# A change to a kernel

A Trainium2 kernel in Tile. Each change is traced through the code before it is run; then its result is given, and at the end why.

## The inputs

From the reference program:

~~~python
D_MODEL = 1024
BATCH = 1
SEQ = 256
DEPTH = 2
CTX_LEN = 256
GRID_W = 64
DA_HEADS = 6
DA_DIM = 32
DA_VDIM = 2 * DA_DIM
MLA_HEADS = 6
MLA_NOPE = 64
MLA_ROPE = 32
MLA_VDIM = 64
MLA_Q_RANK = 256
MLA_KV_RANK = 128
RET_HEADS = 4
RET_DIM = 64
RET_CHUNK = 128
DA_WIDTH = DA_HEADS * DA_VDIM
MLA_WIDTH = MLA_HEADS * MLA_VDIM
RET_WIDTH = RET_HEADS * RET_DIM
MIX_WIDTH = DA_WIDTH + MLA_WIDTH + RET_WIDTH
IN_SPLIT_SIZES = (DA_HEADS * 2 * DA_DIM, DA_HEADS * 2 * DA_DIM, DA_HEADS * DA_VDIM,
                  MLA_Q_RANK, MLA_KV_RANK, MLA_ROPE,
                  RET_WIDTH, RET_WIDTH, RET_WIDTH, RET_WIDTH)
IN_COLS = sum(IN_SPLIT_SIZES)
ATTN_ROT_DIM = 32
ROPE_BASE = 10000.0
Q_BLOCK = 128
N_EXPERTS = 16
N_GROUPS = 4
EXPERTS_PER_GROUP = N_EXPERTS // N_GROUPS
TOPK_GROUP = 1
TOP_K = 2
D_EXPERT = 512
ROUTED_SCALE = 1.0
N_MOD = 6
ALPHA = (2 * DEPTH) ** 0.25
BETA = (8 * DEPTH) ** -0.25
LN_EPS = 1e-5
RMS_EPS = 1e-6
~~~

The reference program's inputs, by name, type and shape:

~~~text
x: float32 [1, 256, 1024]
c: float32 [1, 1024]
ctx: float32 [1, 256, 1024]
c_ctx: float32 [1024]
w_ada: float32 [2, 1024, 6144]
b_ada: float32 [2, 6144]
w_in: float32 [2, 1024, 2592]
da_lambda: float32 [2, 4, 32]
da_subln: float32 [2, 64]
mla_q_norm: float32 [2, 256]
mla_w_uq: float32 [2, 256, 576]
mla_kv_norm: float32 [2, 128]
mla_w_ukv: float32 [2, 128, 768]
ret_decay_f: float32 [2, 4]
ret_decay_b: float32 [2, 4]
w_out: float32 [2, 1024, 1024]
ln1_g: float32 [2, 1024]
ln1_b: float32 [2, 1024]
router_w: float32 [1024, 16]
router_b: float32 [16]
exp_w1: float32 [2, 16, 1024, 512]
exp_w3: float32 [2, 16, 1024, 512]
exp_w2: float32 [2, 16, 512, 1024]
ln2_g: float32 [2, 1024]
ln2_b: float32 [2, 1024]
~~~

## The kernel

This version passes the check below. Parts that the changes do not touch are left out, as marked.

~~~python
import math
from contextlib import ExitStack
import numpy as np
import concourse.bass as bass
import concourse.tile as tile
from concourse import mybir
F32 = mybir.dt.float32
F32R = mybir.dt.float32r
BF = mybir.dt.bfloat16
I32 = mybir.dt.int32
AF = mybir.ActivationFunctionType
ALU = mybir.AluOpType
AX = mybir.AxisListType
PS = bass.MemoryType.PSUM
DRAM = bass.MemoryType.DRAM
DEPTH = 2
ALPHA = float((2 * DEPTH) ** 0.25)
# ... lines 18 to 21 left out
BIG = 8192.0
# ... lines 23 to 36 left out
PLANS = ([_one(14), _one(15), _two(6, 13, 96), _one(0), _one(1), _two(7, 12, 96), _one(2), _two(8, 11, 64), _one(3),
          _two(9, 10, 64), _one(4), _one(5)],
         [_two(15, 14, 64), _two(0, 13, 96), _two(1, 12, 96)] + [_two(j - 1, 14 - j, 64) for j in range(3, 8)])
CST = {}
PRM = {}
BRO = {}
def _columns(table, parts):
    off = 0
    for name, n in parts:
        table[name] = (off, n)
        off += n
    return off
# ... lines 49 to 55 stand in the diff
NBRO = _columns(BRO, [("dec", 16), ("lam", 256), ("rb", 16)])
def _constants():
    f = np.float32
    t = np.zeros((128, NCST), f)
    def put(name, a):
        o, n = CST[name]
        t[:, o:o + n] = np.asarray(a, f).reshape(-1, n) if np.ndim(a) > 1 else a
    i = np.arange(128)
    put("ident", np.eye(128))
    put("dpos", np.maximum(i[None, :] - i[:, None], 0))
    put("dneg", np.maximum(i[:, None] - i[None, :], 0))
    put("cp1", np.tile(i + 1, (128, 1)))
    put("cm", np.tile(128 - i, (128, 1)))
    put("iota", np.tile(i, (128, 1)))
    put("blk", (i[:, None] // 64 == i[None, :] // 64) / 64.0)
    tok = np.arange(256)
    r, c = (tok // 64).astype(f), (tok % 64).astype(f)
    for rot, cn, sn in ((32, "C2d", "S2d"), (64, "C2r", "S2r")):
        n = rot // 4
        fr = (f(10000.0) ** (-np.arange(n, dtype=f) / f(n))).astype(f)
        ang = np.concatenate([r[:, None] * fr, c[:, None] * fr], -1).astype(f)
        cos = np.repeat(np.cos(ang), 2, axis=1)
        sin = np.stack([-np.sin(ang), np.sin(ang)], -1).reshape(256, rot)
        put(cn, cos.reshape(2, 128, rot).transpose(1, 0, 2).reshape(128, 2 * rot))
        put(sn, sin.reshape(2, 128, rot).transpose(1, 0, 2).reshape(128, 2 * rot))
    put("p", i[:, None])
    put("rp", 127 - i[:, None])
    put("eidx", np.tile(np.arange(16), (128, 1)))
    put("xdesc", np.tile(48 - np.arange(48), (128, 1)))
    put("half", np.repeat(np.eye(2), 64, axis=0) / 64.0)
    key = np.tile(15 - np.arange(16), (128, 1))
    key[:, 0], key[:, 1] = -16384, -32768
    put("keya", key)
    slots = np.array([s for plan in PLANS for s in sum(plan, [])])
    ranks, lows, caps = slots.T
# ... lines 91 to 96 stand in the diff
        self.nc, self.aps, self.widths = nc, aps, widths
        self.next = 0
        self.used = 0
        self.tiles = {}
        self.ring_of = {}
        self.rings = []
        self.known = len(aps)
        self.load_of = {}
        self.rooms = []
    def add_ring(self, pool, bufs, tag, limit, halves=False, most=None):
        self.rings.append({"pool": pool, "free": bufs, "bufs": bufs, "tag": tag, "limit": limit, "halves": halves})
        self.pump(most)
# ... lines 109 to 111 left out
    def drop_ring(self):
        r = self.rings.pop()
        assert r["free"] == r["bufs"], (r["free"], r["bufs"])
    def pump(self, most=None, after=None):
        end = min(len(self.aps), self.known) if most is None else min(len(self.aps), self.known, self.next + most)
        while self.next < end:
# ... lines 118 to 126 left out
            if r is None:
                t = self.rooms.pop(0)
                parts = [t[:, 0:1024], t[:, 1024:2048]]
            elif r["halves"]:
# ... lines 131 to 134 left out
            if after is not None:
                self.nc.scalar.copy(parts[0][:, 0:1], after)
            src = self.aps[n]
            if isinstance(src, tuple):
# ... lines 139 to 143 left out
                self.tiles[n] = parts
            else:
                self.tiles[n] = t[:, :self.widths[n]]
                load = self.nc.sync.dma_start(self.tiles[n], src() if callable(src) else src)
# ... lines 148 to 150 left out
    def take(self):
        n = self.used
        self.used += 1
        return self.tiles[n]
    def done(self, n=None):
        n = self.used - 1 if n is None else n
        self.tiles.pop(n)
        r = self.ring_of.pop(n)
# ... lines 159 to 161 left out
class Engine:
    def __init__(self, eng, total, key):
        self._eng, self._total, self._key = eng, total, key
    def __getattr__(self, name):
        f = getattr(self._eng, name)
        def call(*args, **kw):
            n = 0
            for a in list(args) + list(kw.values()):
                if isinstance(a, bass.AP) or hasattr(a, "shape"):
                    n = max(n, int(np.prod(a.shape[1:])))
# ... lines 172 to 174 left out
def build(tc, x_in, ctx_in, wada, win, wout, wexp, wqkv, rw, prm_in, bro_in, lnr, cst_in, out, dbg=None):
# ... lines 176 to 178 left out
    V, A = Engine(nc.vector, load, "V"), Engine(nc.scalar, load, "A")
    G, T, S = nc.gpsimd, nc.tensor, nc.sync
# ... lines 181 to 194 left out
        for n, (_, w) in enumerate(CHUNKS):
# ... lines 196 to 216 left out
    def want_exp(l):
        def by_columns(s, c, n):
            w = weights(l, s, c)
            def half():
# ... lines 221 to 269 left out
    ring = es.enter_context(tc.tile_pool(name="ring", bufs=1))
    hlp = es.enter_context(tc.tile_pool(name="hlp", bufs=4))
    ps = es.enter_context(tc.tile_pool(name="ps", bufs=2, space=PS))
    dr = es.enter_context(tc.tile_pool(name="dr", bufs=1, space=DRAM))
    RA, RB = 3, ((4, 3), (3, 6))
# ... lines 275 to 284 left out
    nc.scalar.dma_start(bro, bass.AP(tensor=bro_in.tensor, offset=bro_in.offset, ap=[[0, 128], [1, NBRO]]))
    def C(name):
        o, n = CST[name]
        return cst[:, o:o + n]
# ... lines 289 to 294 left out
    ident = C("ident")
# ... lines 296 to 305 left out
    def copy(out, in_, eng=None):
        if eng is None:
            n = int(np.prod(out.shape[1:]))
            eng = "A" if load["A"] + n / 1.2 + 170 < load["V"] + n / 0.96 + 70 else "V"
        if eng == "A":
            A.copy(out, in_)
        else:
            V.tensor_copy(out, in_)
# ... lines 314 to 321 left out
    def split(raw, n, pool=None, tags=("wh", "wl"), sub=None, high=None, into=None):
        h, lo = into() if into else ((pool or hlp).tile([128, 1024], F32R, tag=t, name=t) for t in tags)
        if high is None:
            A.copy(h[:, :n], raw)
# ... lines 326 to 329 left out
    def split_win(w, sub=(None, None), into=None, parts=((0, 1), (2, 3))):
        pieces = {}
        for half, qs in enumerate(parts):
            raw = ws.take()
            for n, q in enumerate(qs):
                pieces[q] = split(raw[:, 2 * n * w:2 * n * w + 2 * w], 2 * w, sub=sub[half], into=(into or {}).get(q))
            ws.done()
        return pieces
    def mm3(o, lh, ll, rh, rl, start, stop):
        T.matmul(o, lhsT=lh, rhs=rh, start=start, stop=False, skip_group_check=True)
        T.matmul(o, lhsT=lh, rhs=rl, start=False, stop=False, skip_group_check=True)
        T.matmul(o, lhsT=ll, rhs=rh, start=False, stop=stop, skip_group_check=True)
# ... lines 342 to 351 left out
    def scalars(pool):
# ... lines 353 to 357 left out
        V.tensor_scalar(tri_b, C("dpos"), 0.0, None, op0=ALU.is_gt)
# ... lines 359 to 365 left out
        V.tensor_scalar(ueq, t2, 1.0, None, op0=ALU.is_equal)
        V.scalar_tensor_tensor(t2, t2, -1.0, ueq, op0=ALU.add, op1=ALU.add)
# ... lines 368 to 372 left out
        V.tensor_scalar_min(tm, tm, 0.0)
        V.tensor_sub(lg, tm, t3)
        bl = B("lam").rearrange("p (l a b d) -> p l a b d", l=2, a=2, b=2)
        V.tensor_mul(lamv, bl[:, :, :, 0], bl[:, :, :, 1])
        V.reduce_sum(lams.rearrange("p (l a) -> p l a", l=2), lamv, axis=AX.X)
        A.activation(lams, lams, AF.Exp)
        for l in range(2):
            V.tensor_sub(nlam[:, l:l + 1], lams[:, 2 * l + 1:2 * l + 2], lams[:, 2 * l:2 * l + 1])
            V.tensor_scalar_add(nlam[:, l:l + 1], nlam[:, l:l + 1], -LAM_INIT[l])
            V.tensor_scalar_mul(gsub[:, l:l + 1], R("subln")[:, l:l + 1], 1.0 - LAM_INIT[l])
    modT = [cp.tile([128, 6, 8, 2], F32, name=f"modT{l}") for l in range(2)]
    hsc = cp.tile([128, 2, 8, 2], F32, name="hsc")
# ... lines 385 to 390 stand in the diff
            def run():
                if k == 0:
                    box["o"] = acc()
                w = ws.take()
                for c in range(4):
                    T.matmul(box["o"][32 * c:32 * c + 32, :], lhsT=sc32[:, k, :], rhs=w[:, 512 * c:512 * c + 512],
                             start=(k == 0), stop=(k == 7), skip_group_check=True)
                ws.done()
            return run
        def fin():
            rows = pool.tile([128, 512], F32, tag=tag, name="modrows", bufs=bufs)
            copy(rows, box["o"])
            tp = tpb()
            for q in range(4):
                T.transpose(tp[:, 128 * q:128 * q + 128], rows[:, 128 * q:128 * q + 128], ident)
            v = tp.rearrange("p (q c r) -> p q c r", q=4, c=4)
            for c2 in range(2):
                for c1 in range(2):
                    m = 2 * g + c2
                    b = R("bada")[:, 48 * l + 8 * m + 4 * c1:48 * l + 8 * m + 4 * c1 + 4]
                    V.tensor_tensor(modT[l][:, m, 4 * c1:4 * c1 + 4, :], v[:, :, 2 * c2 + c1, 0:2],
                                    b.unsqueeze(2).to_broadcast([128, 4, 2]), op=ALU.add)
# ... lines 413 to 416 left out
    def first_ada(g, pool):
        o = acc()
        for c in range(2):
            w = ws.take()
            for k in range(4):
                T.matmul(o[32 * k:32 * k + 32, :], lhsT=sc32[:, 4 * c + k, :], rhs=w[:, 512 * k:512 * k + 512],
                         start=(c == 0), stop=(c == 1), skip_group_check=True)
            ws.done()
        rows = pool.tile([128, 512], F32, tag="w5", name="modrows", bufs=3)
        copy(rows, o)
        tp = tpb()
        for q in range(4):
            T.transpose(tp[:, 128 * q:128 * q + 128], rows[:, 128 * q:128 * q + 128], ident)
        m = pool.tile([128, 4, 2], F32, tag="m4", name="m4", bufs=2)
        V.reduce_sum(m, tp.rearrange("p (q c r) -> p q r c", q=4, c=4)[:, :, 0:2, :], axis=AX.X)
        for n in range(2):
            V.tensor_tensor(hsc[:, 1 - n, 2 * g:2 * g + 2, :], m[:, 2 * n:2 * n + 2, :],
                            bias0[:, n, 2 * g:2 * g + 2].unsqueeze(2).to_broadcast([128, 2, 2]), op=ALU.add)
    def gains(name, l):
        return R(name).rearrange("p (l k) -> p l k", l=2)[:, l]
    def post_mods(l):
        m = modT[l]
        rt = cp.tile([128, 4, 2, 8], F32, tag="rt", name="rt")
        for s in range(2):
            V.tensor_copy(rt[:, 0, s, :], m[:, 2, :, s])
            V.tensor_copy(rt[:, 3, s, :], m[:, 5, :, s])
            V.scalar_tensor_tensor(rt[:, 1, s, :], m[:, 4, :, s], 1.0, gains("ln1g", l), op0=ALU.add, op1=ALU.mult)
            V.scalar_tensor_tensor(rt[:, 2, s, :], m[:, 4, :, s], 1.0, gains("ln1b", l), op0=ALU.add, op1=ALU.mult)
            V.tensor_add(rt[:, 2, s, :], rt[:, 2, s, :], m[:, 3, :, s])
        tp = tpb()
        T.transpose(tp[0:64, 0:128], rt.rearrange("p a s k -> p (a s k)"), ident)
        rr = cp.tile([64, 128], F32, tag="rr", name="rr")
        copy(rr, tp[0:64, 0:128])
        nc.scalar.dma_start(rowd[l], rr)
        rows_of[l], rt_of[l] = rr, rt
    def h_scales(l):
        m = modT[l]
        for s in range(2):
            V.scalar_tensor_tensor(hsc[:, 0, :, s], m[:, 1, :, s], 1.0, gains("ln2g", l - 1), op0=ALU.add, op1=ALU.mult)
            V.scalar_tensor_tensor(hsc[:, 1, :, s], m[:, 1, :, s], 1.0, gains("ln2b", l - 1), op0=ALU.add, op1=ALU.mult)
            V.tensor_add(hsc[:, 1, :, s], hsc[:, 1, :, s], m[:, 0, :, s])
    def row(dst, l, a, s):
        src = rowd[l][(a * 2 + s) * 8:(a * 2 + s) * 8 + 8, :]
        nc.scalar.dma_start(dst, bass.AP(tensor=src.tensor, offset=src.offset, ap=[[0, 128], [1, 1024]]))
    def spread(dst, src, q0, scale=1.0):
        K = src.shape[0]
        for n in range(2):
            tp = tpb()
            for k in range(4):
                q = q0 + 4 * n + k
                T.matmul(tp[:, 128 * k:128 * k + 128], lhsT=ident[0:K, q:q + 1].to_broadcast([K, 128]), rhs=src,
                         start=True, stop=True, skip_group_check=True)
            d = dst[:, 512 * n:512 * n + 512]
            if scale == 1.0:
                copy(d, tp)
            else:
                A.activation(d, tp, AF.Copy, scale=scale)
    def lnrow(dst, which, l, queue=None):
        src = lnr[which, l]
        (queue or nc.scalar).dma_start(dst, bass.AP(tensor=src.tensor, offset=src.offset, ap=[[0, 128], [1, 1024]]))
    class Norm:
        def __init__(self, pool, n, bufs=2):
# ... lines 479 to 482 left out
        def half(self, t, j, r):
# ... lines 484 to 541 left out
    def attention(l, mx, at, hH, hL, ready=(), head=None):
        last = l == DEPTH - 1
        NT = 2 if last else 4
        W = NT * 128
        tiles = range(NT)
# ... lines 547 to 586 left out
                KK = [hlp.tile([128, 2, 512], F32R, tag="wh", name="KK") for _ in range(2)]
# ... lines 588 to 668 left out
        def first_stacks():
            prepare, turn = stack_steps(0)
            n0 = len(turn)
            more = stack_steps(1)
# ... lines 673 to 870 left out
        dx = hlp.tile([128, 2, 512], F32, tag="wh", name="dx")
# ... lines 872 to 889 left out
        for dst, src, c0 in ((rkT, zkv, 0), (rqT, zqg, 0), (gT, zqg, 256)):
# ... lines 891 to 940 left out
        for p_ in range(2):
            o = acc()
            for i in tiles:
                oc = o[:, 128 * i:128 * i + 128]
# ... lines 945 to 1005 left out
    def second_norm(l, pool):
        xT, x2 = x1t["T"][:, 0], x1t["t"]
        g = pool.tile([128, 512], F32, tag="w5", name="g2", bufs=3)
        for n, name in enumerate(("ln2g", "ln2b")):
            V.tensor_copy(g[:, 8 * n:8 * n + 8], gains(name, l))
        for k in range(8):
            V.tensor_scalar(xT[:, k], xT[:, k], g[:, k:k + 1], g[:, 8 + k:9 + k], op0=ALU.mult, op1=ALU.add)
        for i in range(2):
            for n in range(2):
                tp = tpb()
                for k in range(4):
                    T.transpose(tp[:, 128 * k:128 * k + 128], xT[:, 4 * n + k, 128 * i:128 * i + 128], ident)
                copy(x2[:, i, 512 * n:512 * n + 512], tp)
    mixer = Mix(0)
    at_stack = ExitStack()
    at = at_stack.enter_context(tc.tile_pool(name="at0", bufs=1, side="right"))
# ... lines 1022 to 1041 left out
    for l in range(DEPTH):
        last = l == DEPTH - 1
        NT = 2 if last else 4
        W = NT * 128
        tiles = range(NT)
        ns = 1 if last else 2
# ... lines 1048 to 1052 left out
        mH, mL = mixer.pair("m", W)
        pieces = []
        def wout_half(pool, tags):
            for half in range(2):
                raw = ws.take()
                for q in range(2):
                    pieces.append(split(raw[:, 1024 * q:1024 * q + 1024], 1024, pool, tags, V if pool else G, high=None if pool else G))
                ws.done()
        wout_half(None, ("wh", "wl"))
        by_time = (0, 1, 2, 6, 7, 3, 4, 5)
        for b in by_time:
            copy(mH[:, b, :], mix[:, b, :])
            V.tensor_sub(low(mL, b)[:, 0], mix[:, b, :], mH[:, b, :].bitcast(F32))
        at_stack.close()
        hps = ExitStack()
# ... lines 1068 to 1074 stand in the diff
            A.copy(h, raw)
            c = 1024 - PF
            V.tensor_tensor(lo[:, :c], raw[:, :c], h[:, :c].bitcast(F32), op=ALU.subtract)
            G.tensor_tensor(lo[:, c:], raw[:, c:], h[:, c:].bitcast(F32), op=ALU.subtract)
            return h, lo
        def wsplits():
            raw = ws.take()
            r = [wsplit(raw[:, 1024 * q:1024 * q + 1024]) for q in range(2)]
            ws.done()
            return r
        first_splits = []
        lns = ExitStack()
        lnp = lns.enter_context(tc.tile_pool(name=f"lnp{l}", bufs=1))
        if last:
# ... lines 1089 to 1105 left out
        for s in range(ns):
            for a in range(2):
                G.tensor_tensor(rws[:, s, :, 16 * a:16 * a + 16], rwt, rt_of[l][:, 1 + a, s].unsqueeze(2).to_broadcast([128, 8, 16]),
                                op=ALU.mult)
            for k in range(8):
                T.matmul(tp[:, 32 * s:32 * s + 32], lhsT=one.to_broadcast([128, 128]), rhs=rws[:, s, k],
                         start=(k == 0), stop=(k == 7), skip_group_check=True)
# ... lines 1113 to 1117 left out
        for i in tiles:
# ... lines 1119 to 1122 left out
            h2 = h2a[:, i, :] if last else lnp.tile([128, 1024], F32, tag="h2", name="h2", bufs=2)
            xT = lnp.tile([128, 8, 128], F32, tag="xT", name="xT", bufs=2)
            halves = [slice(512 * n, 512 * n + 512) for n in range(2)]
# ... lines 1126 to 1134 left out
            if i == NT - 1:
                wos.close()
                if not last:
                    for _ in range(2):
                        first_splits += wsplits()
                mixer.stack.close()
                if not last:
# ... lines 1142 to 1148 left out
                ws.add_ring(ringb, RB[l][0], "w", marks[l], most=None if last else 3)
                if last:
                    ws.add_ring(hlp, 4, ("wh", "wl"), marks[l], True)
            for n, c in enumerate(halves):
                tn = lnp.tile([128, 512], F32, tag="tn", name="tn", bufs=3)
                V.tensor_mul(tn, os_[n], m2r[:, c])
                V.scalar_tensor_tensor(xn[:, c], xn[:, c], ALPHA, tn, op0=ALU.mult, op1=ALU.add)
                tp = tpb()
                for k in range(4):
                    T.transpose(tp[:, 128 * k:128 * k + 128], xn[:, 512 * n + 128 * k:512 * n + 128 * k + 128], ident)
                A.copy(xT[:, 4 * n:4 * n + 4, :], tp.rearrange("p (k t) -> p k t", t=128))
                for k in range(4 * n, 4 * n + 4):
                    T.matmul(lgt[:, 16 * i:16 * i + 16], lhsT=xT[:, k, :], rhs=rws[:, st, k, 0:16], start=(k == 0),
                             stop=(k == 7), skip_group_check=True)
                nrm.half(0, n, xn[:, c])
            _, rs, shift = nrm.finish(True)[0]
            off = lnp.tile([128, 16], F32, tag="off", name="off", bufs=2)
            V.scalar_tensor_tensor(off, csum[:, st, 0:16], shift, csum[:, st, 16:32], op0=ALU.mult, op1=ALU.add)
            V.scalar_tensor_tensor(lgs[:, i], lgt[:, 16 * i:16 * i + 16], rs, off, op0=ALU.mult, op1=ALU.add)
            if i == NT - 1:
                A.activation(tab, rs, AF.Sigmoid)
            def normalised(i=i, xn=xn, h2=h2, rs=rs, shift=shift, gpr=gpr, bpr=bpr):
                A.activation(xn, xn, AF.Identity, bias=shift, scale=rs)
                for c, eng in zip(halves, (V, G)):
# ... lines 1173 to 1180 left out
        rp_ = rbs.enter_context(tc.tile_pool(name=f"rt{l}", bufs=1, side="right"))
        def small(name, shape, dt=F32):
            return rp_.tile([128] + shape, dt, name=name)
# ... lines 1184 to 1205 left out
        V.tensor_tensor(hi, first, second, op=ALU.max)
        V.tensor_tensor(lo_, first, second, op=ALU.min)
# ... lines 1208 to 1214 left out
        V.tensor_tensor(g2, g2, g3, op=ALU.max)
# ... lines 1216 to 1235 left out
        V.tensor_tensor(gm, gm, gwin.unsqueeze(3).to_broadcast([128, NT, 2, 2]), op=ALU.mult)
# ... lines 1237 to 1247 left out
        ring2 = hps.enter_context(tc.tile_pool(name=f"ringc{l}", bufs=1))
        ws.add_ring(ring2, RB[l][1], "w", marks[l], most=None if last else 0)
        pp = acc()
        for i in tiles:
            T.matmul(pp[:, 16 * i:16 * i + 16], lhsT=tri_b, rhs=seb[:, i, :], start=True, stop=(i == 0),
                     skip_group_check=True)
            for j in range(i):
                T.matmul(pp[:, 16 * i:16 * i + 16], lhsT=ones_b, rhs=seb[:, j, :], start=False, stop=(j == i - 1),
                         skip_group_check=True)
# ... lines 1257 to 1268 left out
            V.tensor_tensor(t, p, bc("thr"), op=ALU.is_gt)
            V.tensor_tensor(t, t, bc("beyond"), op=ALU.mult)
# ... lines 1271 to 1274 left out
        V.scalar_tensor_tensor(key, pp[:, 16 * NT:16 * NT + 16], 16.0, C("keya"), op0=ALU.mult, op1=ALU.add)
# ... lines 1276 to 1279 left out
        V.tensor_tensor(s256, key.unsqueeze(1).to_broadcast(bc3), key.unsqueeze(2).to_broadcast(bc3), op=ALU.is_gt)
        V.reduce_sum(rank, s256, axis=AX.X)
        V.tensor_tensor(slot_of, rank.unsqueeze(1).to_broadcast(bc3), CL("srank").unsqueeze(2).to_broadcast(bc3),
                        op=ALU.is_equal)
# ... lines 1284 to 1290 left out
        _, regs = nc.values_load_multi_w_load_instructions(
# ... lines 1292 to 1298 left out
        posm = small("posm", [NT, 16])
# ... lines 1300 to 1303 left out
        ex = exs.enter_context(tc.tile_pool(name=f"ex{l}", bufs=1))
# ... lines 1305 to 1320 left out
        def next_beyond():
# ... lines 1322 to 1331 left out
            xb = small("xb", [1])
# ... lines 1333 to 1355 left out
        def beyond_products(xo, ei, yy, halves_of_tile):
# ... lines 1357 to 1360 left out
            for c in range(6):
# ... lines 1362 to 1377 left out
                if c >= 4:
                    for k in range(2):
                        kk = 2 * (c - 4) + k
                        for n in range(2):
                            T.matmul(yy[:, 512 * n:512 * n + 512], lhsT=xo[0][:, kk, :],
                                     rhs=wt[k][:, 512 * n:512 * n + 512], start=(kk == 0),
                                     stop=(kk == 3), skip_group_check=True)
        halves = [slice(512 * n, 512 * n + 512) for n in range(2)]
        plan = PLANS[l]
        NX = len(plan)
        Os, OTs, gms, xs_of, us, ys_of = {}, {}, {}, {}, {}, {}
# ... lines 1389 to 1393 left out
        def ones_at(t):
            Os[t] = []
            for i in tiles:
                O = rp_.tile([128, 128], F32, tag="O", name="O", bufs=2 * NT)
                for n, s in enumerate(slots_of(l, t)):
                    pos = (pos0 if s < 2 else posm)[:, i, s:s + 1]
                    if n == 0:
                        V.tensor_scalar(O, C("iota"), pos, None, op0=ALU.is_equal)
                    else:
                        V.scalar_tensor_tensor(O, C("iota"), pos, O, op0=ALU.is_equal, op1=ALU.add)
                Os[t].append(O)
        def sums_at(o, O, of):
            for i in tiles:
                T.matmul(o, lhsT=O[i], rhs=of(i), start=(i == 0), stop=(i == NT - 1), skip_group_check=True)
        def gates_at(t, O, o):
            ss = slots_of(l, t)
            w = len(ss)
            sums_at(o[:, 0:2 * w], O, lambda i: (first_two if ss[0] < 2 else gts)[:, i, ss[0]:ss[0] + w])
            def take(dst):
                for n, (_, p0, np_) in enumerate(plan[t]):
                    V.tensor_copy(dst[p0:p0 + np_], o[p0:p0 + np_, 2 * n:2 * n + 1])
            return take
        def transposed_ones(dst, O):
            tp = tpb()
            for i in tiles:
                T.transpose(tp[:, 128 * i:128 * i + 128], O[i], ident)
            copy(dst, tp[:, 0:W])
        def mm6(ops, start, stop, order):
            same = ops[0][0] is ops[1][0]
            for j, ps_ in enumerate(order):
                for n, (o, lh, ll, rh, rl) in enumerate(ops):
                    T.matmul(o, lhsT=ll if ps_ == 2 else lh, rhs=rl if ps_ == 1 else rh,
                             start=start and j == 0 and not (same and n), stop=stop and j == 2 and not (same and not n),
                             skip_group_check=True)
        def up(t, between):
            o = sbig()
            x = xs_of.pop(t)
            for c in range(4):
                if len(plan[t]) == 1:
# ... lines 1433 to 1435 left out
                    ob = o[:, halves[c // 2]]
                    early = len(first_splits) > 0
                    for q in range(2):
                        h, lo = first_splits.pop(0) if early else wsplit(raw[:, 1024 * q:1024 * q + 1024])
                        kk = 4 * (c % 2) + 2 * q
                        mm6([(ob, xH[:, kk + k, :], xL[:, kk + k, :], h[:, halves[k]], lo[:, halves[k]]) for k in range(2)],
# ... lines 1442 to 1444 left out
                else:
                    for c2 in range(2):
                        raw = ws.take()
                        for q in range(2):
                            kk = 4 * (c % 2) + 2 * c2 + q
                            for r0, r1, e in groups(t):
                                T.matmul(o[r0:r1, halves[c // 2]], lhsT=x[:, kk, r0:r1], rhs=raw[e][:, halves[q]],
                                         start=(kk == 0), stop=(kk == 7), skip_group_check=True)
# ... lines 1453 to 1455 left out
            u = ex.tile([128, 512], F32, tag="u", name="u", bufs=2)
            A.activation(u, o[:, 0:512], AF.Sigmoid)
            V.scalar_tensor_tensor(u, u, gms.pop(t), o[:, 0:512], op0=ALU.mult, op1=ALU.mult)
            V.tensor_mul(u, u, o[:, 512:1024])
            us[t] = u
        def hidden(t):
            u = us[t]
            tp = tpb()
            for k in range(4):
                T.transpose(tp[:, 128 * k:128 * k + 128], u[:, 128 * k:128 * k + 128], ident)
            uH = ex.tile([128, 4, 128], F32R, tag="uH", name="uH", bufs=2)
            d = uH.rearrange("p k t -> p (k t)")
            if len(plan[t]) == 1:
                uL = ex.tile([128, 4, 128], F32R, tag="uL", name="uL", bufs=2)
                A.copy(d, tp)
                V.tensor_sub(uL.rearrange("p k t -> p (k t)"), tp, d.bitcast(F32))
                us[t] = uH, uL
            else:
                copy(d.bitcast(F32), tp)
                us[t] = uH[:].bitcast(F32)
        def down(t, between=((),) * 4, final=None, pieces=None):
# ... lines 1477 to 1482 stand in the diff
                    ym = ex.tile([128, 512], F32, tag="u", name="ym", bufs=2)
                    V.tensor_mul(ym, src, final[:, halves[n]])
                    src = ym
                A.copy(yH, src)
                V.tensor_sub(yL, src, yH.bitcast(F32))
                ys_of[t].append((yH, yL))
            if pieces is not None:
                uH, uL = u
                for n in range(2):
                    o = sbig()[:, 0:512]
                    for kk in range(4):
                        h, lo = pieces[kk]
                        for j, (lh, r) in enumerate(((uH, h), (uH, lo), (uL, h))):
                            T.matmul(o, lhsT=lh[:, kk, :], rhs=r[:, halves[n]], start=(kk == 0 and j == 0),
                                     stop=(kk == 3 and j == 2), skip_group_check=True)
# ... lines 1498 to 1502 left out
            if len(plan[t]) == 1:
                o = sbig()
                uH, uL = u
                for kk in range(4):
# ... lines 1507 to 1509 left out
                    mm6([(o[:, halves[n]], uH[:, kk, :], uL[:, kk, :], h[:, halves[n]], lo[:, halves[n]])
# ... lines 1511 to 1515 left out
            elif final is not None:
                o = sbig()
                for n in range(2):
                    for c in range(2):
                        raw = ws.take()
                        for k in range(2):
                            kk = 2 * c + k
                            for r0, r1, e in groups(t):
                                T.matmul(o[r0:r1, halves[n]], lhsT=u[:, kk, r0:r1], rhs=raw[e][:, halves[k]],
                                         start=(kk == 0), stop=(kk == 3), skip_group_check=True)
# ... lines 1526 to 1528 left out
                    parts_of(o[:, halves[n]], n)
                return
            else:
                o = sbig()
                for kk in range(4):
                    raw = ws.take()
                    for n in range(2):
                        for r0, r1, e in groups(t):
                            T.matmul(o[r0:r1, halves[n]], lhsT=u[:, kk, r0:r1], rhs=raw[e][:, halves[n]],
                                     start=(kk == 0), stop=(kk == 3), skip_group_check=True)
# ... lines 1539 to 1541 left out
            for n in range(2):
                parts_of(o[:, halves[n]], n)
        def from_ring():
            t = ringb.tile([128, 2048], F32, tag="w", name="wo", bufs=RB[l][0])
# ... lines 1546 to 1550 left out
        for i in tiles:
            for x in (first_two, gts):
                G.tensor_scalar(x[:, i, :, 1], C("p").to_broadcast([128, x.shape[2]]), 1.0, 128.0 * i + 1.0, op0=ALU.mult,
                                op1=ALU.add)
        V.tensor_copy(first_two[:, :, :, 0], gt[:, :, 0:2])
        def at_slots():
            by_slot(cnt, pp[:, 16 * NT:16 * NT + 16])
            for i in tiles:
                by_slot(gts[:, i, :, 0], gt[:, i])
            end = small("end", [16])
            V.tensor_tensor(end, cnt, CL("thr"), op=ALU.is_gt)
            V.tensor_tensor(end, end, CL("beyond"), op=ALU.mult)
            V.tensor_tensor(end, end, cnt, op=ALU.add)
            for m in range(NM):
                V.tensor_scalar(VX[:, m, :], end, 128.0 * (m + 1), None, op0=ALU.is_gt)
        if last:
            at_slots()
            f = x1t["f"]
            G.memset(f, 0.0)
            gains1 = ex.tile([16, 128], F32, name="gains1")
            for n in range(2):
                nc.scalar.dma_start(gains1[8 * n:8 * n + 8], lnr[n, l].rearrange("(k c) -> k c", c=128))
            def first_gain(which, op):
                lr = ex.tile([128, 1024], F32, name="lr")
                spread(lr, gains1, 8 * which, ALPHA)
                for i in tiles:
                    G.tensor_tensor(x1[:, i, :], x1[:, i, :], lr, op=op)
            def pick(dst, O):
# ... lines 1579 to 1589 left out
            def to_tokens(j):
                O = Os.pop(j)
                OTs[j] = rp_.tile([128, W], F32R, tag="OT", name="OT", bufs=3)
# ... lines 1593 to 1595 left out
            def combine(j, n, dst):
                yH, yL = ys_of[j][n]
                for i in tiles:
                    oc = acc()
                    OT = OTs[j][:, 128 * i:128 * i + 128]
                    T.matmul(oc, lhsT=OT, rhs=yH, start=True, stop=False, skip_group_check=True)
                    T.matmul(oc, lhsT=OT, rhs=yL, start=False, stop=True, skip_group_check=True)
                    d = dst(i)[:, halves[n]]
                    V.tensor_add(d, d, oc)
            def combines(j):
                return [lambda n=n: combine(j, n, lambda i: f[:, i]) for n in range(2)]
# ... lines 1607 to 1615 left out
            beyond = tiles_beyond()
            m5r = ex.tile([128, 1024], F32, name="m5r")
            spread(m5r, rows_of[l], 48)
            with tc.manual_schedule(engines=only_pe):
                for j in range(1, NX):
                    steps = [[], [lambda j=j: to_tokens(j)], [], []]
                    if j > 1:
                        steps[0] = [lambda j=j: hidden(j - 1)]
                    if j != 2:
                        steps[2] = combines(0 if j == 1 else j - 2)
                    if j + 1 < NX:
                        ones_at(j + 1)
                    up(j, steps)
                    if j in (2, 4):
                        first_gain(j // 2 - 1, (ALU.mult, ALU.add)[j // 2 - 1])
                    if j + 1 < NX:
# ... lines 1632 to 1634 left out
                hidden(NX - 1)
                first, second = combines(NX - 2)
                def so_far(c, eng):
                    for i in tiles:
                        eng.tensor_tensor(f[:, i, c], f[:, i, c], m5r[:, c], op=ALU.mult)
                        eng.tensor_tensor(x1[:, i, c], x1[:, i, c], f[:, i, c], op=ALU.add)
                down(NX - 1, [[first, lambda: so_far(halves[0], V)], [second, lambda: so_far(halves[1], G)],
                              [lambda: combine(NX - 1, 0, lambda i: x1[:, i])], []], m5r)
                combine(NX - 1, 1, lambda i: x1[:, i])
            rows2 = ring2.tile([128, 2048], F32, tag="w", name="rows2", bufs=RB[l][1])
# ... lines 1645 to 1647 left out
            for _ in range(3):
                ws.drop_ring()
            with tc.For_i(0, beyond, 1):
                ei, pj, gj = next_beyond()
                gp = acc()
                O = [ones_beyond(i, pj) for i in tiles]
                for i in tiles:
                    T.transpose(gp[:, 128 * i:128 * i + 128], O[i], ident)
                sums_at(gp[:, 256:258], O, lambda i: gj[:, i])
                gpl = small("gpl", [1])
                V.tensor_copy(gpl, gp[:, 256:257])
                ot = ex.tile([128, 512], F32, tag="u", name="ot", bufs=2)[:, 0:W]
                V.tensor_copy(ot, gp[:, 0:W])
                xo = ex.tile([128, 8, 128], F32, name="xo", tag="x", bufs=2)
                pick(xo, O)
                yy = sbig()
                beyond_products((xo[:, 0:4], xo[:, 4:8]), ei, yy, from_ring)
                for n in range(2):
                    yo = ex.tile([128, 512], F32, tag="yH", name="yo", bufs=2)
                    V.scalar_tensor_tensor(yo, yy[:, halves[n]], gpl, m5r[:, halves[n]], op0=ALU.mult, op1=ALU.mult)
                    for i in tiles:
                        oc = acc()
                        T.matmul(oc, lhsT=ot[:, 128 * i:128 * i + 128], rhs=yo, start=True, stop=True)
                        V.tensor_add(x1[:, i, halves[n]], x1[:, i, halves[n]], oc)
            a, b = x1[:, 0], x1[:, 1]
            junk = ex.tile([128, 1024], F32, name="lr")
            ab = ex.tile([128, 4], F32, name="ab")
            A.activation(junk, b, AF.Copy, scale=1.0 / 1024, accum_out=ab[:, 0:1])
            A.activation(junk, b, AF.Square, scale=1.0 / 32, accum_out=ab[:, 1:2])
            nrm = Norm(ex, 1)
            for n in range(2):
                nrm.half(0, n, a[:, halves[n]])
            mean, rs, _ = nrm.finish(False)[0]
# ... lines 1681 to 1685 left out
            for c in halves:
                V.scalar_tensor_tensor(a[:, c], a[:, c], mean, g2r[:, c], op0=ALU.subtract, op1=ALU.mult)
            for c in halves:
                V.scalar_tensor_tensor(a[:, c], a[:, c], rs, b2r[:, c], op0=ALU.mult, op1=ALU.add)
                S.dma_start(out[0:128, c], a[:, c])
            for c in halves[::-1]:
                A.activation(b[:, c], b[:, c], AF.Identity, bias=ab[:, 2:3], scale=ab[:, 1:2])
                (V if c.start == 0 else G).tensor_tensor(b[:, c], b[:, c], g2r[:, c], op=ALU.mult)
            for c in halves:
                V.tensor_tensor(b[:, c], b[:, c], b2r[:, c], op=ALU.add)
                nc.scalar.dma_start(out[128:256, c], b[:, c])
            rbs.close()
        else:
            tmpi = small("tmpi", [1])
            NXG = 3
            xg = [ex.tile([128, 1024], F32, name=f"xg{n}", tag=f"xg{n}") for n in range(NXG)]
# ... lines 1702 to 1707 stand in the diff
                V.scalar_tensor_tensor(gi, ll[:, 1:2], -1.0, tmpi, op0=ALU.add, op1=ALU.add)
                G.indirect_dma_start(out=x, out_offset=None, in_=h2d[:, :],
                                     in_offset=bass.IndirectOffsetOnAxis(ap=gi, axis=0),
                                     bounds_check=W - 1, oob_is_err=False)
            def lists(t):
                ll = acc()
                take = gates_at(t, Os[t], ll)
                gather(xg[t % NXG], ll)
# ... lines 1716 to 1723 stand in the diff
                    for k in range(4):
                        T.transpose(tp[:, 128 * k:128 * k + 128], x[:, 512 * g + 128 * k:512 * g + 128 * k + 128], ident)
                    d = dst[:, 4 * g:4 * g + 4, :].rearrange("p k t -> p (k t)")
                    A.copy(d, tp)
                    if ll is not None:
                        V.tensor_sub(ll[:, 4 * g:4 * g + 4, :].rearrange("p k t -> p (k t)"), tp, d.bitcast(F32))
            def tokens(t):
                xH = ex.tile([128, 8, 128], F32R, tag="xH", name="xH")
                if len(plan[t]) == 1:
                    xL = ex.tile([128, 8, 128], F32R, tag="xL", name="xL")
                    place(xH, xg[t % NXG], xL)
                    xs_of[t] = xH, xL
                else:
                    xs_of[t] = xH[:].bitcast(F32)
                    place(xs_of[t], xg[t % NXG])
            def add_to_stream(k, oc, share=False):
                for s in range(2):
                    if share and s:
                        t = tile2("uL", "t")[:, 0]
                        A.activation(t, oc[:, 256:512], AF.Copy, scale=modT[l][:, 5, k, 1:2])
                        G.tensor_tensor(xT[:, 1, k], xT[:, 1, k], t, op=ALU.add)
# ... lines 1745 to 1760 stand in the diff
                    ones_at(t)
                    lists(t)
                ws.pump(after=gms[1])
                for t in range(2):
                    to_tokens(t)
# ... lines 1766 to 1773 stand in the diff
                        steps[0].insert(0, lambda t=t: hidden(t - 1))
                    if t + NXG < NX:
                        ones_at(t + NXG)
                    up(t, steps)
                    if t + 1 < NX:
                        tokens(t + 1)
                    if t == 1:
                        beyond = tiles_beyond()
                    more = [[], [lambda t=t: lists(t + NXG)], [], [lambda t=t: to_tokens(t + NXG)]]
                    if t + NXG >= NX:
                        more = [[]] * 4
                    if t:
                        down(t - 1, more)
# ... lines 1787 to 1795 stand in the diff
                    pieces += wsplits()
            for _ in range(2):
                ws.drop_ring()
            with tc.For_i(0, beyond, 1):
                ei, pj, gj = next_beyond()
                O = [rp_.tile([128, 128], F32, tag="O", name="O", bufs=2 * NT) for _ in tiles]
                for i in tiles:
# ... lines 1803 to 1815 stand in the diff
                V.tensor_scalar_mul(yo, yy.rearrange("p (k c) -> p k c", c=128), gpl)
                for k in range(8):
                    oc = acc()
                    T.matmul(oc, lhsT=yo[:, k], rhs=ot, start=True, stop=True)
                    add_to_stream(k, oc)
            ws.rings[0]["limit"] = 10 ** 9
            ws.known = marks["known", 1]
            ws.pump()
            means = [tpb()[:, 0:256] for _ in range(2)]
            sums = {}
            def stats_of(s, k):
                x = xT[:, s, k]
                T.matmul(means[s], lhsT=mean_of.to_broadcast([128, 128]), rhs=x, start=(k == 0), stop=(k == 7),
                         skip_group_check=True)
                if k == 0:
                    sums[s] = ex.tile([128, 256], F32, name=f"sums{s}")
                sq = tile2("uH", "sq")[:, 0] if k else sums[s]
                A.activation(sq, x, AF.Square)
                if k:
                    (G if s else V).tensor_tensor(sums[s], sums[s], sq, op=ALU.add)
            abs_, stats, norm = {}, {}, {}
            def by_token(s):
                row_ = ex.tile([128, 256], F32, name=f"mean{s}")
                A.copy(row_[0:1], means[s][0:1])
                norm[s] = sbig()
                o = norm[s][:, 0:4]
                for i in range(2):
                    c = slice(128 * i, 128 * i + 128)
                    T.matmul(o[:, i:i + 1], lhsT=row_[0:1, c], rhs=one[0:1], start=True, stop=True, skip_group_check=True)
                    T.matmul(o[:, 2 + i:3 + i], lhsT=sums[s][:, c], rhs=mean_of, start=True, stop=True, skip_group_check=True)
                mv = ex.tile([128, 4], F32, name=f"mv{s}")
                ab_ = abs_[s] = ex.tile([128, 2, 2], F32, name=f"ab{s}")
                V.tensor_copy(mv, o)
                V.tensor_tensor(ab_[:, 0], mv[:, 0:2], mv[:, 0:2], op=ALU.mult)
                V.scalar_tensor_tensor(ab_[:, 0], mv[:, 2:4], LN_EPS, ab_[:, 0], op0=ALU.add, op1=ALU.subtract)
# ... lines 1851 to 1853 left out
            def on_partitions(s):
                tp = norm[s] = norm[s][:, 512:1024]
                for a in range(2):
                    for i in range(2):
                        c = 256 * a + 128 * i
                        T.matmul(tp[:, c:c + 128], lhsT=abs_[s][:, a, i:i + 1].to_broadcast([128, 128]), rhs=ident,
                                 start=True, stop=True, skip_group_check=True)
                stats[s] = tile2("yH", "r")
                A.copy(stats[s].rearrange("p a t -> p (a t)"), tp)
            with tc.manual_schedule(engines={mybir.EngineType.DVE, mybir.EngineType.PE}):
                down(NX - 1, more + [[]], pieces=pieces)
                for k in range(8):
                    combine(NX - 1, k, True)
# ... lines 1867 to 1872 left out
            ready = split_win(CHUNKS[0][1], (G, None))
# ... lines 1874 to 1880 left out
            with tc.manual_schedule(engines={mybir.EngineType.DVE, mybir.EngineType.Activation}):
# ... lines 1882 to 1885 left out
                def normalise(n, s, k0, k1):
# ... lines 1887 to 1889 left out
                    for a, op in ((0, ALU.mult), (1, ALU.add)):
                        (G if n > 1 and n % 2 and a else V).tensor_tensor(x, x, src[:, a:a + 1].to_broadcast(sh), op=op)
                def modulate(n, s, k0, k1):
# ... lines 1893 to 1896 left out
                    A.copy(hH[:, k0:k1, 256 * s:256 * s + 256], hf[:, 0:k1 - k0])
                def lower(n, s, k0, k1):
                    for k in range(k0, k1):
                        (G if k % 2 else V).tensor_tensor(low(hL, k)[:, 0, 256 * s:256 * s + 256], hfs[n][:, k - k0],
# ... lines 1901 to 1903 left out
                for n, j in enumerate(jobs):
# ... lines 1905 to 1966 left out
~~~

## The check

Each version is built for the chip and then run in the instruction-level simulator with its race detector on. The run must end, and the outputs must be finite and agree with the reference within bounds. A version can fail by a data race, a semaphore race, a deadlock, NaN or inf, wrong values, a read of memory that it has not written, or a refusal by the build. The simulator fills memory that was never written with NaN and refuses most reads of bytes that still belong to an earlier tile. Tile gives a tile its slot at its first write; tiles of one tag take their slots in the order in which the code first writes them, while other ready work may be reordered; a deadlock over slots is found when the kernel is built. The race detector takes semaphore waits and drains, with what follows from them, as order. Queue order serves between TensorE's matmuls and transposes, except in the row-tile case below; on another engine it does not order a compute instruction's write after an earlier compute instruction's read, whatever the distance. It also counts as data races, when nothing orders them, two engines on one PSUM bank and 32-partition quadrant, reads included; two matmuls from different row tiles of one tiling mode into one bank and quadrant; and two Pool instructions in which different Q7 cores both read or both write the same 16 partitions, the cores being counted from each operand's start partition. A wait on an engine's compute instruction covers its earlier compute instructions. Most reads of SBUF or PSUM bytes last written under another tensor's name are refused, padding included.

## Change 1, to the kernel above

~~~diff
--- before.py
+++ after.py
@@ -49,7 +49,7 @@
 NCST = _columns(CST, [("ident", 128), ("dpos", 128), ("dneg", 128), ("cm", 128),
                       ("iota", 128), ("last", 1), ("blk", 128), ("C2d", 64), ("S2d", 64), ("C2r", 128), ("S2r", 128),
                       ("p", 1), ("rp", 1), ("eidx", 16), ("xdesc", 48),
-                      ("half", 2), ("keya", 16), ("srank", 32), ("thr", 32), ("beyond", 32)])
+                      ("half", 2), ("keya", 16), ("srank", 32), ("thr", 32), ("beyond", 32), ("row0", 16)])
 CST["cp1"] = (CST["iota"][0] + 1, 128)
 NPRM = _columns(PRM, [("c", 8), ("cc", 8), ("subln", 2), ("qn", 4), ("kvn", 2), ("lgp", 8),
                       ("ln1g", 16), ("ln1b", 16), ("ln2g", 16), ("ln2b", 16), ("bada", 96)])
@@ -91,6 +91,7 @@
     put("srank", np.tile(ranks, (128, 1)))
     put("thr", np.tile(np.where(lows == 0, caps, 0) + 0.5, (128, 1)))
     put("beyond", np.tile(128 - caps, (128, 1)))
+    put("row0", np.tile([128 * t for t, x in enumerate(PLANS[0]) for _ in x], (128, 1)))
     return t
 class Stream:
     def __init__(self, nc, aps, widths):
@@ -385,6 +386,9 @@
     rowd = [dr.tile([64, 128], F32, name=f"rowd{l}") for l in range(2)]
     rows_of, rt_of = {}, {}
     h2d = dr.tile([512, 1024], F32, name="h2d")
+    BY_ROWS = len(PLANS[0]) - 2
+    ZROW = 128 * BY_ROWS
+    yd = dr.tile([ZROW + 1, 1024], F32, name="yd")
     def ada(l, g, pool, tag, bufs):
         box = {}
         def step(k):
@@ -1068,7 +1072,7 @@
         if last:
             hp2 = hps.enter_context(tc.tile_pool(name=f"hp2{l}", bufs=1))
             h2a = hp2.tile([128, NT, 1024], F32, name="h2a")
-        PF = 512
+        PF = 384
         def wsplit(raw):
             h = hlp.tile([128, 1024], F32R, tag="wh", name="wh")
             lo = hlp.tile([128, 1024], F32R, tag="wl", name="wl")
@@ -1477,6 +1481,11 @@
             u = us.pop(t)
             ys_of[t] = []
             def parts_of(src, n):
+                if not last and t < BY_ROWS:
+                    rows = ex.tile([128, 512], F32, tag=("yH", "yL")[n], name="rows", bufs=2)
+                    copy(rows, src)
+                    nc.scalar.dma_start(yd[128 * t:128 * t + 128, halves[n]], rows)
+                    return
                 yH = ex.tile([128, 512], F32R, tag="yH", name="yH", bufs=2)
                 yL = ex.tile([128, 512], F32R, tag="yL", name="yL", bufs=2)
                 if final is not None:
@@ -1702,6 +1711,33 @@
             for t in xg:
                 A.activation(t.rearrange("p (a b) -> p a b", b=128), ident.unsqueeze(1).to_broadcast([128, 8, 128]),
                              AF.Copy, scale=0.0)
+            zeros = small("zeros", [8])
+            V.memset(zeros, 0.0)
+            nc.scalar.dma_start(yd[ZROW:ZROW + 1].rearrange("a (p c) -> (a p) c", p=128), zeros)
+            place_ = small("place_", [NT, 16])
+            off_ = small("off_", [NT, 16])
+            two = small("two", [NT, 2])
+            twoi = small("twoi", [NT, 2], I32)
+            def rows_of_tokens():
+                V.tensor_scalar(off_, posm, 127.5, BIG, op0=ALU.is_gt, op1=ALU.mult)
+                V.tensor_scalar(place_, posm, 0.0, BIG, op0=ALU.is_lt, op1=ALU.mult)
+                V.tensor_tensor(off_, off_, place_, op=ALU.add)
+                V.tensor_tensor(place_, posm, C("row0")[:, None, :].to_broadcast([128, NT, 16]), op=ALU.add)
+                V.tensor_tensor(place_, place_, off_, op=ALU.add)
+                V.tensor_reduce(two[:, :, 0], place_, axis=AX.X, op=ALU.min)
+                V.tensor_tensor(off_, place_, two[:, :, 0:1].to_broadcast([128, NT, 16]), op=ALU.is_equal)
+                V.scalar_tensor_tensor(place_, off_, BIG, place_, op0=ALU.mult, op1=ALU.add)
+                V.tensor_reduce(two[:, :, 1], place_, axis=AX.X, op=ALU.min)
+                V.tensor_scalar_min(two, two, float(ZROW))
+                V.tensor_copy(twoi, two)
+            def token_rows():
+                r = [ex.tile([128, 1024], F32, name=f"fr{i}", tag=f"xg{i}") for i in tiles]
+                for n, op in enumerate((ALU.bypass, ALU.add)):
+                    for i in tiles:
+                        G.indirect_dma_start(out=r[i], out_offset=None, in_=yd[:, :],
+                                             in_offset=bass.IndirectOffsetOnAxis(ap=twoi[:, i, n:n + 1], axis=0),
+                                             bounds_check=ZROW, oob_is_err=False, compute_op=op)
+                return r
             def gather(x, ll):
                 gi = rp_.tile([128, 1], I32, tag="gi", name="gi", bufs=4)
                 V.tensor_scalar(tmpi, ll[:, 1:2], 0.0, BIG, op0=ALU.is_equal, op1=ALU.mult)
@@ -1716,8 +1752,10 @@
                 gms[t] = rp_.tile([128, 1], F32, tag="gp", name="gp", bufs=NXG + 2)
                 take(gms[t])
             def to_tokens(t):
-                OTs[t] = rp_.tile([128, W], F32R, tag="OT", name="OT", bufs=NXG + 3)
-                transposed_ones(OTs[t], Os.pop(t))
+                O = Os.pop(t)
+                if t >= BY_ROWS:
+                    OTs[t] = rp_.tile([128, W], F32R, tag="OT", name="OT", bufs=2)
+                    transposed_ones(OTs[t], O)
             def place(dst, x, ll=None):
                 for g in range(2):
                     tp = tpb()
@@ -1745,16 +1783,19 @@
                         continue
                     V.scalar_tensor_tensor(xT[:, s, k], oc[:, 256 * s:256 * s + 256], modT[l][:, 5, k, s:s + 1],
                                            xT[:, s, k], op0=ALU.mult, op1=ALU.add)
-            def combine(t, k, share=False):
+            def combine(t, k, share=False, rows=None):
                 c = slice(128 * (k % 4), 128 * (k % 4) + 128)
                 oc = acc()
+                for i, r in enumerate(rows or ()):
+                    T.matmul(oc[:, 128 * i:128 * i + 128], lhsT=r[:, 128 * k:128 * k + 128], rhs=ident, start=(i == 0),
+                             stop=False, is_transpose=True, skip_group_check=True)
                 for n, y in enumerate(ys_of[t][k // 4]):
-                    T.matmul(oc, lhsT=y[:, c], rhs=OTs[t], start=(n == 0), stop=(n == 1), skip_group_check=True)
+                    T.matmul(oc, lhsT=y[:, c], rhs=OTs[t], start=(n == 0 and not rows), stop=(n == 1), skip_group_check=True)
                 add_to_stream(k, oc, share)
             def tile2(tag, name):
                 return ex.tile([128, 2, 256], F32, tag=tag, name=name, bufs=2)
-            def combines(t):
-                return [[lambda k=k: combine(t, k) for k in (2 * q, 2 * q + 1)] for q in range(4)]
+            def combines(t, rows=None):
+                return [[lambda k=k: combine(t, k, rows=rows) for k in (2 * q, 2 * q + 1)] for q in range(4)]
             level()
             with tc.manual_schedule(engines=only_pe):
                 for t in range(2):
@@ -1766,8 +1807,9 @@
                 tokens(0)
                 at_slots()
                 ones_at(2)
+                rows_of_tokens()
                 for t in range(NX):
-                    steps = combines(t - 2) if t > 1 else [[] for _ in range(4)]
+                    steps = [[] for _ in range(4)]
                     if t == 0:
                         steps[1], steps[3] = [lambda: lists(2)], [lambda: to_tokens(2)]
                     if t:
@@ -1787,9 +1829,11 @@
                     else:
                         for x in sum(more, []):
                             x()
+                    if t == BY_ROWS:
+                        by_token_ = token_rows()
                 hidden(NX - 1)
                 pieces = []
-                more = combines(NX - 2)
+                more = combines(NX - 2, by_token_)
                 for x in more.pop(0):
                     x()
                 for c in range(2):
@@ -1803,13 +1847,15 @@
                     V.tensor_scalar(O[i], C("iota"), pj[:, i:i + 1], None, op0=ALU.is_equal)
                 ll = acc()
                 sums_at(ll[:, 0:2], O, lambda i: gj[:, i])
-                gather(xg[0], ll)
+                xb = ring2.tile([128, 2048], F32, tag="w", name="xb", bufs=RB[l][1])
+                xb, ot = xb[:, 0:1024], xb[:, 1024:1024 + W]
+                G.memset(xb, 0.0)
+                gather(xb, ll)
                 gpl = small("gpl", [1])
                 V.tensor_copy(gpl, ll[:, 0:1])
-                ot = rp_.tile([128, W], F32R, tag="OT", name="ot", bufs=NXG + 3)[:].bitcast(F32)
                 transposed_ones(ot, O)
                 xo = ex.tile([128, 8, 128], F32R, tag="xH", name="xo")[:].bitcast(F32)
-                place(xo, xg[0])
+                place(xo, xb)
                 yy = sbig()
                 beyond_products((xo[:, 0:4], xo[:, 4:8]), ei, yy, from_ring)
                 yo = ex.tile([128, 8, 128], F32R, tag="xL", name="yo")[:].bitcast(F32)
~~~

### Trace

1. The hunks in order.
- `NCST` gains `row0` (16 columns, 64 bytes per partition), and `_constants` fills it.
- DRAM tile `yd` [1281,1024] is new, with `BY_ROWS` and `ZROW`.
- `PF` goes from 512 to 384, which moves the V/G split column in `wsplit`.
- `parts_of` gains an early path: `rows` in tag yH or yL, then a DMA to `yd`.
- `zeros`, `place_`, `off_`, `two`, `twoi`, `rows_of_tokens` and `token_rows` (tags xg0 to xg3) are new.
- `to_tokens` builds OT only for t >= `BY_ROWS`; OT bufs go from 6 to 2.
- `combine` and `combines` take `rows`, with `is_transpose` matmuls into the `acc()` bank.
- The loop no longer combines per tile, and calls `token_rows()` at t == `BY_ROWS`.
- The beyond loop uses a `ring2` tile for `xb` and `ot` instead of xg[0] and an OT tile.

2. Constants. `PLANS[0]` holds 12 tiles: 8 singles and 4 pairs, 16 slots. So NX = 12, `BY_ROWS` = 10, `ZROW` = 1280. `row0` lists 0, 128, 256, 256, 384 and so on in slot order, 16 values, which fits ("row0", 16). The array given to `put` is 128x16. `CST["cp1"]` hangs on iota's offset, which does not move because row0 is appended last.

3. Is every byte of `yd` written before it is read? `down(t)` for t = 0..9 calls `parts_of` for n = 0 and 1, each writing `yd[128 * t:128 * t + 128, halves[n]]`: rows 0..1279, all 1024 columns. A pair's two groups (96+32 or 64+64) fill all 128 partitions of `o`. Row 1280 comes from `zeros` [128,8] through a rearrange to 128x8 = 1024 elements. In the loop, `down(t - 1, more)` at t = 10 is `down(9)`, and `token_rows()` stands after it. Tile orders the DRAM read behind the DMA writes, since the read names `yd[:, :]`. Nothing in `yd` is left unwritten.

4. Index arithmetic. A token chosen in slot s at `posm` = 5, tile 3, gives 384 + 5 = 389. An unchosen slot, or one past its cap, should be below 0 or above 127.5 and gains 8192. The formula of `posm` is partly unseen; the printed `t = p > thr` and `t * beyond` shifts (96 for a 32-row second half, 128 - cap for a first) agree with that. Ordinary misses, such as -1 + 256 + 8192, stay far above 1280.
The first min gives the lowest place. `is_equal` marks it, BIG is added, and the second min gives the next. `tensor_scalar_min(..., 1280)` sends misses and tiles 10 and 11 (rows from 1280 up) to the zero row. Two misses in one pair tile may tie, but both are clamped. All values are integers far below 2^24, so fp32 and the cast to I32 are exact.
Slots 0 and 1 use `pos0` in `ones_at` but `posm` here; the lines filling `posm` are left out, while its shape [NT,16] covers them.

5. Which tokens does each path serve? Tiles 0..9 go through `yd`; tiles 10 and 11 go through `combine` with OT; overflow goes through the beyond loop. Nothing is counted twice: a tile-10 row is clamped to zeros. Rows beyond a slot's count are finite and never indexed.

6. Accumulating gather. For n = 0, `bypass` writes r[i]; for n = 1, `add` reads and writes it. The Trainium skill (DMA page) says an accumulate must wait for the earlier DMA's semaphore, and queue order is not enough. Both name r[i] as `out`, so Tile places that wait (write after write). Accumulate belongs to GpSimd's DMA, which `G` is. The duplicate-index warning concerns scatter; here each destination row is one partition, named once. `bounds_check=ZROW` admits 1280, so no row is skipped.

7. Slots of fr0..fr3. Tags xg0..xg2 have one buffer each. The last accesses of the old tiles are `tokens(9)`, `tokens(10)` and `tokens(11)`; `tokens(11)` is called at t = 10 before `token_rows()`. `lists(t + NXG)` ends at t = 8. The beyond loop no longer names xg[0]. So each release depends only on earlier instructions and the slot opens. xg3 is a fresh slot.

8. PSUM in `combine(10, k, rows=...)`. oc is one bank of 512 fp32. Transpose i = 0 has start=True, clearing the bank's bits; i = 1..3 have start=False onto columns 128, 256 and 384, whose bits are clear, so they overwrite. The yH and yL products then have `start=(n == 0 and not rows)` = False and must add. Does an fp32 transpose set the written bits? The PSUM page excepts bf16 and fp8 outputs and says an fp32 transpose did set them; the never-accumulate rule is for 1- and 2-byte elements. The sum is r.T + y.T·OT, with lhsT = r's 128x128 block and rhs = `ident`, all fp32 with an fp32 output. All are TensorE instructions on one full row tile, so queue order serves.

9. Tags yH and yL. `rows` for n = 0 uses yH, n = 1 yL, two buffers each, released after the DMA. Tile 10 then takes 2 yH and 2 yL. `down(11, ..., pieces=pieces)` needs those back; `combines(10)`'s first step runs before the loop and the rest are passed as `more`, the same arrangement as the old final tile. The sizes (512 columns of 4 bytes) match.

10. OT with bufs=2: only tiles 10 and 11 allocate, live together until the end. `ot` no longer uses the tag, so nothing wants a third. `Os.pop(t)` still drops O; its release needs only the `sums_at` matmuls, and eight O buffers hold two sets. `transposed_ones` writes every column of OT before `combine`.

11. Beyond loop. After two `drop_ring` calls (ring2 and ringb), each ring has all its buffers free by the assert. `xb` takes a ring2 slot with 2048 columns; `xb[:, 0:1024]` is fully memset, then partly overwritten by the gather, ordered by Tile. `ot` = columns 1024..1535 is wholly written by `transposed_ones`. Columns 1536 and up are never read. `from_ring` draws on ringb, so it does not compete. fr tiles stay live across the loop and nothing there touches them.

12. Space and `PF`. ex grows by 4096 bytes (xg3); the right-side pool loses 4 x 2048 = 8192 and gains about 600; constants gain 64. That peak shrinks. The full total cannot be formed. `wsplit`'s V takes columns 0..639 and G 640..1023, with no gap.

13. Operand legality. V reads and writes SBUF in `rows_of_tokens`; the broadcasts use step 0 inside the free dimensions. `copy(rows, src)` reads PSUM on A or V, never Pool. The new ACT-queue DMA reads SBUF. `C("row0")[:, None, :]` is ordinary indexing of an access pattern.

14. Forecast. No certain fault appears. The riskiest new access is the accumulation onto transposed rows in `oc`, closed by the fp32 bit-setting and `start=(n == 0 and not rows)`. Next is the `yd` gather, closed by `token_rows()` standing after `down(9)`. The remaining doubt is the unseen `posm` lines and how the builder treats an `is_transpose` matmul within a group. A pass is expected.

Verdict before the run: it passes the check (chance of passing: 77 in 100).

### Result

The version passed the check. It also gave the right result on a Trainium2 chip.

## Why change 1 passed

A near version deadlocked:

~~~text
DeadlockException: Deadlock detected!
Tile w152_6482 (needed by I-6483, InstDMACopy from kernel.py::148) is waiting for a slot of tag 'w' of pool 'ring' (bufs=3); all of that tag's slots are held by w149_6280, w150_6282, w151_6284.
Tile wh_6474 (needed by I-6476, InstTensorCopy from kernel.py::174) is waiting for a slot of tag 'wh' (without tag= or offset=, a tile's tag is its name) of pool 'hlp' (bufs=4); all of that tag's slots are held by wh_6085, wh_6090, wh_6095, wh_6100.
Tile xb_6159 (needed by I-6106, BassTileLoopBlock from kernel.py::1843) is waiting for a slot of tag 'xg0' of pool 'ex0' (bufs=1); all of that tag's slots are held by fr0_5875.
[cut]
~~~

From that version to this one:

~~~diff
--- before.py
+++ after.py
@@ -1848,10 +1848,10 @@
                 ll = acc()
                 sums_at(ll[:, 0:2], O, lambda i: gj[:, i])
-                xb = ex.tile([128, 1024], F32, tag="xg0", name="xb")
+                xb = ring2.tile([128, 2048], F32, tag="w", name="xb", bufs=RB[l][1])
+                xb, ot = xb[:, 0:1024], xb[:, 1024:1024 + W]
                 G.memset(xb, 0.0)
                 gather(xb, ll)
                 gpl = small("gpl", [1])
                 V.tensor_copy(gpl, ll[:, 0:1])
-                ot = rp_.tile([128, W], F32R, tag="OT", name="ot", bufs=2)[:].bitcast(F32)
                 transposed_ones(ot, O)
                 xo = ex.tile([128, 8, 128], F32R, tag="xH", name="xo")[:].bitcast(F32)
~~~

The place that could most easily have broken is the beyond loop's choice of slots. `combines(NX - 2, by_token_)` runs only its first step (k = 0, 1) before `tc.For_i(0, beyond, 1)`. The other three steps go through `down(NX - 1, more + [[]], pieces=pieces)` after it. Each `combine` with `rows` transposes out of all four `r`, so fr0 to fr3 stay held across the loop.

The near version took `xb` from tag `xg0`, one buffer. The message names it: the BassTileLoopBlock waits for that slot, held by fr0_5875, whose last reader stands behind the loop. That is the cycle. The waits on `w` and `wh` likely follow from it. The near version's `ot`, a third tile of `OT` with `bufs=2`, would likely have stuck too, since `OTs[10]` and `OTs[11]` also have readers after the loop; the message as printed does not name it.

This version takes both from `ring2.tile([128, 2048], ...)`, tag "w", after `ws.drop_ring()` asserts `r["free"] == r["bufs"]`. The old kernel used `xg[0]` safely because that tile itself was reused and no fr tile held the tag. The rule, that a tile waits for a slot when all of its tag's slots are held by earlier tiles, comes from the message.

The trace in hindsight. Steps 7, 10 and 11 decided it: `xg0` not renamed in the loop, no third OT, and fr tiles live across the loop while `xb` and `ot` sit in a freed ring slot. One slip, in step 10: O's "release needs only the `sums_at` matmuls" is false for tiles 10 and 11, where `transposed_ones(OTs[t], O)` also reads O before the loop; the conclusion stands. The other recounts hold: 12 tiles, 16 slots, `ZROW` 1280, 4096 bytes gained against 8192 lost. Step 4 rested on the left-out lines filling `posm`. The passes in simulator and on the chip settle that doubt for these inputs, and also the fp32 `is_transpose` matmul opening an accumulation group.

To carry over. When a change keeps tiles live past a loop for readers that follow it, check every tile the loop allocates under the same tag: with all the tag's buffers held by those tiles, and their readers unable to be reordered before the loop, the loop block can never get its slot.
